# A change to a kernel

A Trainium2 kernel in raw Bass. Each change is traced through the code before it is run; then its result is given, and at the end why.

## The inputs

From the reference program:

~~~python
D_MODEL = 1024
BATCH = 1
SEQ = 256
DEPTH = 1
MIX_WIDTH = D_MODEL
ATT_HEADS = 8
ATT_HEAD_DIM = 64
ATT_W = ATT_HEADS * ATT_HEAD_DIM
ROPE_DIM = ATT_HEAD_DIM // 4
ROPE_THETA = 500000.0
MOBA_BLOCK = 256
MOBA_TOPK = 3
Q_BLOCK = 64
MLSTM_HEADS = 4
MLSTM_QK_DIM = 64
MLSTM_V_DIM = 128
ML_QK_W = MLSTM_HEADS * MLSTM_QK_DIM
ML_V_W = MLSTM_HEADS * MLSTM_V_DIM
MLSTM_CHUNK = 64
D_FF = 4 * D_MODEL
EPS = 1e-6
IN_SPLITS = (ATT_W, ATT_W, ATT_W, ML_QK_W, ML_QK_W, ML_V_W, ML_V_W, MLSTM_HEADS, MLSTM_HEADS)
IN_WIDTH = 3 * ATT_W + 2 * ML_QK_W + 2 * ML_V_W + 2 * MLSTM_HEADS
DEPTH_2 = 2
ATTN_HEADS = 4
HEAD_DIM = 64
ATTN_W = ATTN_HEADS * 2 * HEAD_DIM
ROT_DIM = HEAD_DIM // 4
Q_BLOCK_2 = 128
CONV_W = 512
CONV_K = 31
D_FF_2 = ((int(math.ceil(8 * D_MODEL / 3)) + 255) // 256) * 256
N_BRANCH = 2
Q_OFF = 0
K_OFF = Q_OFF + ATTN_W
V_OFF = K_OFF + ATTN_W
C_OFF = V_OFF + ATTN_W
G_OFF = C_OFF + 2 * CONV_W
N_IN = G_OFF + N_BRANCH * D_MODEL
N_MOD = 6
def setup_inputs(seed=0):
    out = dict(first_inputs(seed))
    for name, value in second_inputs(seed + 1).items():
        if name != "x":
            out[name + "_2"] = value
    return out
def setup_inputs(seed=0):
    import zlib
    import numpy as np
    out = dict(_drawn_inputs(seed))
    spreads = {}
    factors = {'b_igate': 28.357,
     'g_mlstm_out': 3.505,
     'g_mix_post': 3.405,
     'g_mlp_pre': 4.018,
     'g_mlp_post': 4.231,
     'ada_b_2': 3.423,
     'norm1_g_2': 8.0,
     'lambda_q1_2': 6.925,
     'lambda_k1_2': 5.012,
     'subln_g_2': 38.71,
     'dw_conv_b_2': 25.402,
     'conv_ln_g_2': 45.947,
     'conv_ln_b_2': 43.769,
     'norm2_g_2': 8.0,
     'final_g_2': 32.152,
     'lambda_q2_2': 2.698}
    for name, (base, spread) in spreads.items():
        noise = np.random.default_rng([zlib.crc32(name.encode()), seed]).standard_normal(out[name].shape)
        drawn = base * np.exp(spread * noise) if base else spread * noise
        out[name] = __import__('jax').numpy.asarray(drawn.astype(out[name].dtype))
    for name, factor in factors.items():
        out[name] = (out[name] * factor).astype(out[name].dtype)
    return out
~~~

## The kernel

This version passes the check below. Parts that the changes do not touch are left out, as marked.

~~~python
from contextlib import ExitStack
import numpy as np
import concourse.bass as bass
from concourse import mybir
F32 = mybir.dt.float32
F32R = mybir.dt.float32r
I32 = mybir.dt.int32
ALU = mybir.AluOpType
ACT = mybir.ActivationFunctionType
AX = mybir.AxisListType
P = 128
S = 256
TT = S // P
D = 1024
KD = D // P
GF = 512
GT = GF // P
CK = 4
RING = 3
LEAD = 2
EPS = 1e-6
EPS_SUB = 1e-5
QK = 64
# ... lines 24 to 28 left out
TAPS_IN_UNIT = (8, 8, 8, 8, 8, 8, 14, 14)
UNITS = 8
TAPS = 31
WARM = 4
MH = 4
F0 = 32
LAYERS = 2
MODS = 48
ADA_W = D
ADA_T = ADA_W // P
ADA_GROUPS = MODS // ADA_T
ADA_RING = 3
ADA_P = KD
LAMBDA_INIT = [0.8 - 0.6 * float(np.exp(-0.3 * l)) for l in range(LAYERS)]
MAGIC = 1.5 * 2.0 ** 23
# ... lines 44 to 52 stand in the diff
    c[:, C_ID:C_ID + P] = np.eye(P)
    half = QK // 8
# ... lines 55 to 66 stand in the diff
    c[:, C_ADD + 2 * P:C_ADD + 3 * P] = tri
    up = np.where(i[:, None] <= i[None, :], 0.0, -1e30)
    c[:, C_UP:C_UP + P] = up
    c[:, C_UP + 2 * P:C_UP + 3 * P] = up
    return c
class Tally:
# ... lines 73 to 77 left out
    def seen(self, name):
        return self.n.get(name, 0)
class Own:
    def __init__(self, eng, sem, steps):
        self.eng, self.sem, self.steps, self.n, self.last = eng, sem, steps, Tally(), None
    def __call__(self, ins, name=None, value=None):
        name = name or self.steps
        ins.then_inc(self.sem(name), 1)
        self.last = name, value or self.n(name)
        return self.last[1]
    def settle(self):
        self.eng.wait_ge(self.sem(self.last[0]), self.last[1])
def plan(t):
    chunks, groups = [], {}
    def group(name, w, cols, tiles, start=0):
# ... lines 93 to 127 left out
def two_blocks(nc, t, consts, out):
    chunks, groups = plan(t)
# ... lines 130 to 137 left out
    for window, count, share in stages:
# ... lines 139 to 151 left out
    for name, ap, tiles in srcs:
# ... lines 153 to 155 left out
    landed, count = [], [0] * RING
# ... lines 157 to 164 left out
    with ExitStack() as ctx:
        def sb(name, shape, dt=F32, on=ctx):
            return on.enter_context(nc.sbuf_tensor(name, shape, dt))
# ... lines 168 to 170 left out
        def sem(name):
            if name not in sems:
                sems[name] = nc.alloc_semaphore(name)
            return sems[name]
        gate_rows_dram = nc.dram_tensor("gate_rows_dram", [MH, 2 * S], F32).ap()
        mm = ps("mm", [P, 4, GF])
        pa = ps("pa", [P, GF])
        pv = [ps(f"pv{i}", [P, GF]) for i in range(3)]
# ... lines 179 to 183 left out
        cst = sb("cst", [P, C_ALL])
        x = sb("x", [P, KD, S])
        act_hi = sb("act_hi", [P, KD, S], F32R)
        act_lo = sb("act_lo", [P, KD, S], F32R)
        hf = sb("hf", [P, 4, S])
        sq = sb("sq", [P, KD, S])
        rstd = sb("rstd", [P, 2, S])
# ... lines 191 to 198 left out
        nlam = sb("nlam", [P, LAYERS])
        mixA = ExitStack()
        qk1 = sb("qk1", [P, KD, S], on=mixA)
        v1 = sb("v1", [P, TT, GF], on=mixA)
# ... lines 203 to 208 stand in the diff
        wg = sb("wg", [P, KD, F0 + MH], on=mixA)
        att = ExitStack()
        att_hi = sb("att_hi", [P, 4, S], F32R, on=att)
        att_lo = sb("att_lo", [P, 4, S], F32R, on=att)
        att.close()
        hng = sb("hng", [P, KD, S], on=mixA)
# ... lines 215 to 222 left out
        posf = sb("posf", [1, 2 * S], on=start)
# ... lines 224 to 236 left out
        mixB = ExitStack()
        qk2 = sb("qk2", [P, KD, S], on=mixB)
        v2 = sb("v2", [P, TT, GF], on=mixB)
        gates = sb("gates", [P, 16, S], on=mixB)
        cu = sb("cu", [P, GT, S + TAPS - 1], on=mixB)
        cacc = sb("cacc", [P, GT, S], on=mixB)
        csq = sb("csq", [P, GT, S], on=mixB)
        on = sb("on", [P, GT, S], on=mixB)
        sB = sb("sB", [P, 2, 3 * P], on=mixB)
# ... lines 246 to 251 stand in the diff
        last.close()
        u_hi = sb("u_hi", [P, 32, S], F32R)
# ... lines 254 to 260 stand in the diff
            return parT[:, at:at + tiles]
        def banks(name):
            g = groups[name][0]
            return mm[:, 2 * (g % 2):2 * (g % 2) + 2, :]
        def tile_of(src, f):
            return src[:, f // 2, (f % 2) * S:(f % 2) * S + S]
        def freed(name):
            g = groups[name][0]
            return f"group_free{g % 2}", g // 2 + 1
# ... lines 270 to 279 left out
        def _(sp):
            sp.dma_start(cst[:, 0:C_ADD], consts[:, 0:C_ADD]).then_inc(sem("squares_loaded"), 16)
# ... lines 282 to 288 left out
            for c, (nk, parts) in enumerate(chunks):
                while j < pieces and ada_pos[j] + 3 == c:
# ... lines 291 to 293 left out
                    src = t["ada_w_2"][i // ADA_GROUPS, k * P:(k + 1) * P, i % ADA_GROUPS * ADA_W:(i % ADA_GROUPS + 1) * ADA_W]
                    sp.dma_start(ada_raw[:, j % ADA_RING, :], src).then_inc(sem(f"ada_loaded{j % ADA_RING}"), 16)
                    j += 1
                if c >= RING:
                    if whole[c - RING]:
                        sp.wait_ge(sem("mm_done"), c - RING + 1)
                    else:
                        sp.wait_ge(sem("lo_done"), int(splits[c - RING]))
                if c == 2:
                    sp.dma_start(cst[:, C_ADD:], consts[:, C_ADD:]).then_inc(sem("const_loaded"), 16)
                for at, w, src in parts:
                    sp.dma_start(raw[:, c % RING, 0:nk, at:at + w], src).then_inc(sem(f"raw_loaded{c % RING}"), 16)
# ... lines 306 to 312 left out
        def _(pe):
            n = Tally()
            def bank(i):
                used = n.seen(f"bank{i}")
                n(f"bank{i}")
                if used:
                    pe.wait_ge(sem(f"bank{i}_free"), used)
                return pa if i == "a" else pv[i]
            def full(ins, i):
                ins.then_inc(sem(f"bank{i}_full"), 1)
                filled(i)
            def wait(name, by=1):
                pe.wait_ge(sem(name), n(name, by))
# ... lines 326 to 349 left out
            def chunk(name, j, *acts, token_major=False, ready=None, per=1):
# ... lines 351 to 355 left out
                for kk in range(nk):
# ... lines 357 to 372 left out
                    elif not (name in ahead_of_norm and j == len(ids) - 1):
                        ins = tile_products(b0, c % RING, kk, k, range(GT), acts, ends)
                if name in ahead_of_norm and j == len(ids) - 1:
                    for tiles, done in (((0, 1), "half_done"), ((2, 3), None)):
                        for kk in range(nk):
                            if kk == nk - 1 and done is None:
# ... lines 379 to 385 stand in the diff
                        if done:
                            ins.then_inc(sem(done), 1)
                ins.then_inc(sem("mm_done"), 1)
# ... lines 389 to 397 left out
            def product(name, *acts, **kw):
                for j in range(len(groups[name][1])):
                    chunk(name, j, *acts, **kw)
            def sum_squares():
                bank("a")
                for pair in range(KD // 2):
                    wait("sq_ready")
# ... lines 405 to 407 left out
            def token_sums(tiles):
                for k in tiles:
                    for tt in range(TT):
                        ins = pe.matmul(bank("a")[:, tt:tt + 1] if (k, tt) == (0, 0) else pa[:, tt:tt + 1], sq[:, k, tt * P:tt * P + P],
                                        ones[:, 0:1], start=(k == 0 and tt == 0), stop=(k == KD - 1), skip_group_check=True)
                return ins
# ... lines 414 to 421 stand in the diff
                    wait("sq_ready")
# ... lines 423 to 442 stand in the diff
            turned = []
            def turn(p):
                wait("probs_ready")
                b = bank(1)
                turned.append(n.seen("bank1"))
# ... lines 448 to 450 left out
            def apply_v(pt, v, f0, width, r0, last):
                pe.wait_ge(sem("bank1_free"), turned.pop(0))
# ... lines 453 to 462 left out
            for j in range(4):
# ... lines 464 to 466 left out
                b = bank(i)
                for a, k in enumerate((2 * j, 2 * j + 1)):
# ... lines 469 to 484 stand in the diff
            for i in range(LAYERS * GT):
# ... lines 486 to 506 stand in the diff
                q, k = mqk[r, h // 2, :], mqk[r, 2 + h // 2, :]
                pe.matmul(b[:, 0:S], k[:, 0:P], q, start=True, stop=True)
                full(pe.matmul(b[:, S:3 * P], k[:, P:S], q[:, P:S], start=True, stop=True), 0)
            def m_sums(h):
                wait("mweights_ready")
                b = bank(2)
# ... lines 513 to 519 left out
            def out_pieces(half, ks):
                name = ("out", half)
                g, ids = groups[name]
                for k in ks:
# ... lines 524 to 529 left out
                    if kk == CK - 1:
                        ins.then_inc(sem("mm_done"), 1)
            for i in range(UNITS):
# ... lines 533 to 537 left out
                else:
                    out_pieces(0, (0, 1))
                    for g in (3, 4):
                        pe.wait_ge(sem(freed(("in", g))[0]), freed(("in", g))[1])
# ... lines 542 to 544 left out
                if u == 0:
                    pe.wait_ge(sem(freed(("in", 2))[0]), freed(("in", 2))[1])
# ... lines 547 to 569 left out
            for g in range(8):
                product(("up", g), act_hi, act_lo, ready="norm_ready" if g == 0 else None)
                if g == 0:
                    bank("a")
                    wait("sq_added")
# ... lines 575 to 580 left out
            for late in (True, False):
                if late:
                    sum_squares_late(((6, 7),))
                else:
                    sum_squares()
                keep_warm()
            for l in range(LAYERS):
# ... lines 588 to 603 stand in the diff
                    if 0 in ks:
                        begin(name, 0)
                    if half == 0:
                        wait("o_ready")
                    for k in ks:
# ... lines 609 to 619 stand in the diff
                        scores(qk2, i + 1)
                    if i % 2 == 0 and i >= 2:
                        if i == 2:
                            pe.wait_ge(sem(freed((l, "in", 2))[0]), freed((l, "in", 2))[1])
                        apply_v(ptB, v2, (i // 2 - 1) * P, P, 0, True)
                        heads_at.append(filled.seen(2))
                    if i % 2 == 1:
                        turn(pB[:, 1, :])
                    if i % 2 == 1 and i >= 3:
                        head_squares()
# ... lines 630 to 642 stand in the diff
                for half in range(2):
                    chunk((l, "conv", half), 0, csq, ready=None if half else "uc_ready")
                for j in range(2):
                    for half in range(2):
                        chunk((l, "out", half), j, act_hi, act_lo, ready=None if half else "mixed_split", per=2)
                sum_squares_late()
# ... lines 649 to 656 left out
            def turn_output(kh, to):
                wait("outf_ready", GT)
# ... lines 659 to 667 left out
            for tiles in ((4, 5), (6,), (7,)):
                wait("sq_ready")
# ... lines 670 to 673 left out
        def _(act):
            a = Own(act, sem, "act_step")
            n = Tally()
            def wait(name, by=1):
                act.wait_ge(sem(name), n(name, by))
            def full(i):
                wait(f"bank{i}_full")
                return pa if i == "a" else pv[i]
            def split(c):
                if c >= NCH or whole[c]:
                    return
                act.wait_ge(sem(f"raw_loaded{c % RING}"), landed[c])
                if c >= RING:
                    act.wait_ge(sem("mm_done"), c - RING + 1)
                nk = chunks[c][0]
                a(act.activation(hi[:, c % RING, 0:nk, :], raw[:, c % RING, 0:nk, :], ACT.Copy), "hi_done")
            def steps(name):
                for c in groups[name][1]:
                    split(c + LEAD)
            def complete(name):
                act.wait_ge(sem("mm_done"), groups[name][1][-1] + 1)
# ... lines 695 to 721 left out
            def squares_early():
                log_tables()
                for k in (slice(0, 2), slice(2, 4)):
                    wait("x_ready")
                    a(act.activation(sq[:, k, :], x[:, k, :], ACT.Square), "sq_ready")
            def squares_late(name):
                for k in (slice(4, 6), slice(6, 7), slice(7, 8)):
                    if k.stop < KD:
                        wait("x_ready")
# ... lines 731 to 738 stand in the diff
            def high(src, dst, ready, done, scale=1.0):
                wait(ready)
                a(act.activation(dst, src, ACT.Copy, scale=scale), done)
# ... lines 742 to 747 left out
            def take_turned(pt):
                a(act.activation(pt, full(1)[:, 0:3 * P], ACT.Copy), "bank1_free")
            for r, ap, tiles in list(pack.values())[::2]:
                act.dma_start(rows[r:r + tiles, :], ap.rearrange("(r p) -> r p", p=P)).then_inc(sem("params_loaded"), 16)
# ... lines 752 to 768 stand in the diff
            a(act.activation(tabs[:, :, :], tabs[:, :, :], other(ACT.Sin)), "tables_ready")
            split(groups[("in", 1)][1][1] + LEAD)
            evacuate(("in", 1), qk1[:, 4:8, :])
            log_tables()
            split(groups[("in", 2)][1][0] + LEAD)
# ... lines 774 to 844 left out
            def first_squares(stage, gain):
                log_tables()
                src = complete((stage, 0))
# ... lines 848 to 851 left out
            def post_norm(stage):
                wait("half_done")
                src = banks((stage, 1))
# ... lines 855 to 887 left out
            for l in range(LAYERS):
# ... lines 889 to 893 left out
                for part in range(2):
                    name, k = (l, "in", 3 + part), slice(2 * part, 2 * part + 2)
                    steps(name)
                    src = complete(name)
# ... lines 898 to 962 left out
                steps((l, "down", 0))
# ... lines 964 to 973 left out
        def _(pool):
            p = Own(pool, sem, "pool_step")
            for r, ap, tiles in list(pack.values())[1::2]:
                pool.dma_start(rows[r:r + tiles, :], ap.rearrange("(r p) -> r p", p=P)).then_inc(sem("more_params_loaded"), 16)
            pairs = lamr[:].rearrange("o (l c) i d -> o l c i d", c=2)
            for i, name in enumerate(("lambda_q1_2", "lambda_k1_2", "lambda_q2_2", "lambda_k2_2")):
                for l in range(LAYERS):
                    pool.dma_start(pairs[0:1, l, i // 2, i % 2, :], t[name][l:l + 1, :]).then_inc(sem("lam_loaded"), 16)
            p(pool.memset(wg[:, :, :], 0.0))
            p.settle()
# ... lines 984 to 989 stand in the diff
            n = Tally()
            def wait(name, by=1):
                dve.wait_ge(sem(name), n(name, by))
            def full(i):
                wait(f"bank{i}_full")
                return pv[i]
            def link(ins, name=None, value=None):
                v(ins, name, value)
                v.settle()
            def split(c):
                if c >= NCH or whole[c]:
                    return
                dve.wait_ge(sem("hi_done"), int(splits[c]))
                nk = chunks[c][0]
                v(dve.tensor_tensor(lo[:, c % RING, 0:nk, :], raw[:, c % RING, 0:nk, :], hi[:, c % RING, 0:nk, :].bitcast(F32),
                                    ALU.subtract), "lo_done")
            def ada_columns(c):
                if c not in ada_at:
                    return
                l, q = ada_at[c]
                mc = slice(l * MODS + q * ADA_T, l * MODS + (q + 1) * ADA_T)
                link(dve.tensor_tensor(modT[:, mc], full(2)[:, 0:ADA_T], adabT[:, mc], ALU.add), "bank2_free")
# ... lines 1012 to 1027 left out
            def steps(name):
                for c in groups[name][1]:
                    advance(c)
            def complete(name):
                dve.wait_ge(sem("mm_done"), groups[name][1][-1] + 1)
                return banks(name)
            def low(src, d_hi, d_lo, hi_done, done, scale=None, shift=None):
                wait(hi_done)
                h = d_hi.bitcast(F32)
                if scale is not None:
                    ins = dve.scalar_tensor_tensor(out=d_lo, in0=src, scalar=scale, in1=h, op0=ALU.mult, op1=ALU.subtract)
                elif shift is not None:
                    ins = dve.scalar_tensor_tensor(out=d_lo, in0=src, scalar=shift, in1=h, op0=ALU.add, op1=ALU.subtract)
# ... lines 1041 to 1060 stand in the diff
                    w = convw[:, GT * l + k, j:j + 1]
                    src = cu[:, k, j:j + S]
                    name = "conv_done" if j == TAPS - 1 else f"conv_step{k}"
                    if j == 0:
                        v(dve.tensor_scalar(cacc[:, k, :], src, w, pcols(("convb", l))[:, k:k + 1], ALU.mult, ALU.add), name)
                    else:
                        dve.wait_ge(sem(f"conv_step{k}"), v.n.seen(f"conv_step{k}"))
                        v(dve.scalar_tensor_tensor(out=cacc[:, k, :], in0=src, scalar=w, in1=cacc[:, k, :], op0=ALU.mult, op1=ALU.add), name)
                    yield
            def softmax_max(u, s):
                b = full(0)
                i = u % 2
                for q, (lo_, hi_) in enumerate(((0, P), (P, 3 * P))):
                    v(dve.tensor_tensor_reduce(out=s[:, i, lo_:hi_], in0=b[:, lo_:hi_], in1=cst[:, C_ADD + lo_:C_ADD + hi_], scale=-SCALE,
                                               scalar=FAR, op0=ALU.add, op1=ALU.min, accum_out=small[:, 2 + 2 * i + q:3 + 2 * i + q]),
# ... lines 1076 to 1090 stand in the diff
                tmp, r = hf[:, 0, :], hf[:, 1, :]
                link(dve.tensor_scalar(tmp, ang, 1.0 / (2.0 * np.pi), MAGIC, ALU.mult, ALU.add))
                link(dve.tensor_scalar(tmp, tmp, MAGIC, None, ALU.subtract))
                link(dve.scalar_tensor_tensor(out=r, in0=tmp, scalar=-TWO_PI[0], in1=ang, op0=ALU.mult, op1=ALU.add))
                link(dve.scalar_tensor_tensor(out=r, in0=tmp, scalar=-TWO_PI[1], in1=r, op0=ALU.mult, op1=ALU.add))
                link(dve.scalar_tensor_tensor(out=r, in0=tmp, scalar=-TWO_PI[2], in1=r, op0=ALU.mult, op1=ALU.add))
                link(dve.tensor_scalar(tabs[:, i, 0:S], r, BEFORE_PI, -BEFORE_PI, ALU.min, ALU.max))
                link(dve.scalar_tensor_tensor(out=r, in0=tabs[:, i, 0:S], scalar=-1.0, in1=tabs[:, i, 0:S], op0=ALU.mult, op1=ALU.max))
                link(dve.tensor_scalar(tabs[:, i, S:2 * S], r, -1.0, PI / 2, ALU.mult, ALU.add), "angles_ready" if i else None)
            v(dve.memset(small[:, 0:1], EPS))
            v(dve.memset(small[:, 1:2], EPS_SUB), "eps_ready")
            for j in range(4):
                i = 2 * (j % 2)
                b = full(i)
# ... lines 1105 to 1113 stand in the diff
            v(dve.tensor_copy(parT[:], b[:, 0:NROW]))
# ... lines 1115 to 1122 stand in the diff
            link(dve.tensor_tensor(ca[:, 1, :], ca[:, 0, :], pcols("c"), ALU.mult), "c_ready")
            wait("lam_loaded", 16 * 4 * LAYERS)
            link(dve.tensor_tensor(lamp[0:1, :, :], lamr[0:1, :, 0, :], lamr[0:1, :, 1, :], ALU.mult))
            v(dve.tensor_reduce(lams[0:1, 0:4], lamp[0:1, :, :], AX.X, ALU.add), "lam_dots_ready")
# ... lines 1127 to 1151 stand in the diff
                link(dve.tensor_tensor_scan(gate[:, 4, :], gate[:, 3, :], gate[:, 7, :], 0.0, ALU.add, ALU.add))
                link(dve.tensor_tensor(gate[:, 5, :], gate[:, 0, :], gate[:, 4, :], ALU.subtract))
                link(dve.tensor_tensor_scan(gate[:, 6, :], gate[:, 5, :], gate[:, 5, :], 0.0, ALU.max, ALU.max))
# ... lines 1155 to 1171 left out
            v(dve.tensor_scalar(gate[:, 1, :], b[F0:F0 + MH, 0:S], gbias[F0:F0 + MH, :], None, ALU.add), "bank2_free")
# ... lines 1173 to 1198 left out
            def m_final(h):
# ... lines 1200 to 1203 left out
                if h == 0:
                    dve.wait_ge(sem(freed(("in", 5))[0]), freed(("in", 5))[1])
# ... lines 1206 to 1210 left out
                v(dve.tensor_copy(hf[:, h % 2, :], full(2)[:, 0:S]), "bank2_free")
# ... lines 1212 to 1223 left out
                    link(dve.tensor_copy(acol[:].rearrange("p t h -> p (t h)"), full(0)[:, 0:8]), "bank0_free")
# ... lines 1225 to 1249 left out
            split(groups[("out", 1)][1][0] + LEAD)
            n("bank2_full", MH)
# ... lines 1252 to 1258 stand in the diff
                v(dve.scalar_tensor_tensor(out=hf[:, f, :], in0=tile_of(banks(name), f), scalar=gain[:, k:k + 1], in1=rstd[:, 0, :],
                                           op0=ALU.mult, op1=ALU.mult), *(freed(name) if f == GT - 1 else ()))
            def rooted_pair(pair):
                z = hf[:, 2 * pair:2 * pair + 2, :]
                v(dve.tensor_tensor(z, z, rstd[:, 0:1, :].to_broadcast([P, 2, S]), ALU.mult))
            def add_pair(pair):
# ... lines 1265 to 1267 left out
            def post_norm(stage, gain, low_part=None):
                wait("rstd_ready")
                n("half_done")
                dve.wait_ge(sem(freed((stage, 0))[0]), freed((stage, 0))[1])
# ... lines 1272 to 1294 left out
            wait("sq_ready", 4)
            v(dve.tensor_tensor(sq[:, 0:2, :], sq[:, 0:2, :], sq[:, 2:4, :], ALU.add))
            link(dve.tensor_tensor(sq[:, 4:6, :], sq[:, 4:6, :], sq[:, 6:8, :], ALU.add))
            v(dve.tensor_tensor(sq[:, 0:2, :], sq[:, 0:2, :], sq[:, 4:6, :], ALU.add), "sq_added")
            def relu_up(g):
                src = complete(("up", g)).rearrange("p b (a s) -> p (b a) s", a=2)
# ... lines 1301 to 1323 left out
            def update(name, half, gain):
                src = banks(name)
# ... lines 1326 to 1341 left out
            for l in range(LAYERS):
# ... lines 1343 to 1350 left out
                def gated(part):
                    name, value = freed((l, "in", 3 + part))
                    dve.wait_ge(sem(name), value)
                    k = slice(2 * part, 2 * part + 2)
                    u = cu[:, k, TAPS - 1:]
                    link(dve.scalar_tensor_tensor(out=u, in0=csq[:, k, :], scalar=1.0, in1=u, op0=ALU.add, op1=ALU.mult))
                def taps(count):
                    for _ in range(count):
# ... lines 1359 to 1365 stand in the diff
                    taps(TAPS_AT_IN[i])
                    if i == 2:
                        gated(1)
                softmax_max(0, sB)
                def probs2(i):
# ... lines 1371 to 1374 left out
                    if c:
                        link(dve.tensor_scalar(r, r, nlam[:, l:l + 1], None, ALU.mult))
                        wait("first_scaled", 2)
                        for q, (lo_, hi_) in enumerate(((0, P), (P, 3 * P))):
# ... lines 1379 to 1384 stand in the diff
                                               op0=ALU.mult, op1=ALU.mult), "o_ready")
                def gate_branch(branch, half):
                    at = (8 if branch == "conv" else 0) + 4 * half
                    g = gates[:, at:at + 4, :]
                    link(dve.scalar_tensor_tensor(out=g, in0=g, scalar=1.0, in1=complete((l, branch, half)).rearrange("p b (a s) -> p (b a) s", a=2),
                                                  op0=ALU.add, op1=ALU.mult), *freed((l, branch, half)))
                for i in range(UNITS):
                    name, j = todoB(l)[i]
                    count = TAPS_IN_UNIT[i]
                    taps(count // 2)
                    probs2(i)
                    advance(groups[name][1][j])
                    if i == UNITS - 1:
                        heads_normed(slice(0, 2))
                    taps(count - count // 2)
# ... lines 1400 to 1410 stand in the diff
                    v(dve.scalar_tensor_tensor(out=cacc[:, k, :], in0=cacc[:, k, :], scalar=pcols(("lng", l))[:, k:k + 1], in1=rstd[:, 0, :],
                                               op0=ALU.mult, op1=ALU.mult), "ln_ready")
                for half in range(2):
                    gate_branch("attn", half)
                for half in range(2):
                    steps((l, "conv", half))
# ... lines 1417 to 1430 left out
                for g in range(11):
                    steps((l, "ffn", g))
                    src = complete((l, "ffn", g))
# ... lines 1434 to 1479 left out
~~~

## The check

Each version is built for the chip and then run in the instruction-level simulator with its race detector on. The run must end, and the outputs must be finite and agree with the reference within bounds. A version can fail by a data race, a semaphore race, a deadlock, NaN or inf, wrong values, a read of memory that it has not written, or a refusal by the build. The simulator fills memory that was never written with NaN and refuses most reads of bytes that still belong to an earlier tile. The race detector takes semaphore waits and drains, with what follows from them, as order. Queue order serves between TensorE's matmuls and transposes, except in the row-tile case below; on another engine it does not order a compute instruction's write after an earlier compute instruction's read, whatever the distance. It also counts as data races, when nothing orders them, two engines on one PSUM bank and 32-partition quadrant, reads included; two matmuls from different row tiles of one tiling mode into one bank and quadrant; and two Pool instructions in which different Q7 cores both read or both write the same 16 partitions, the cores being counted from each operand's start partition. A wait on an engine's compute instruction covers its earlier compute instructions. Most reads of SBUF or PSUM bytes last written under another tensor's name are refused, padding included.

## Change 1, to the kernel above

~~~diff
--- before.py
+++ after.py
@@ -44,9 +44,9 @@
 TWO_PI = (6.28125, 0.0019350051879882812, 3.0199157663446332e-07)
 PI = float(np.float32(np.pi))
 BEFORE_PI = 3.1415925
-C_ID, C_ROT, C_ONE = 0, P, 2 * P
-C_ADD, C_UP, C_FREQ = 3 * P, 6 * P, 9 * P
-C_ALL = 9 * P + 1
+C_ID, C_ONE = 0, P
+C_ADD, C_UP, C_FREQ = 2 * P, 5 * P, 8 * P
+C_ALL = 8 * P + 1
 def constants():
     c = np.zeros((P, C_ALL), np.float32)
     i = np.arange(P)
@@ -55,12 +55,8 @@
     freq = 500000.0 ** (-np.arange(0, 2 * half, 2, dtype=np.float32) / np.float32(2 * half))
     for p in range(P):
         d = p % QK
-        if d < half:
-            c[p + half, C_ROT + p] = -1.0
-        elif d < 2 * half:
-            c[p - half, C_ROT + p] = 1.0
         if d < 2 * half:
-            c[p, C_FREQ] = freq[d % half]
+            c[p, C_FREQ] = freq[d % half] * (-1.0 if d < half else 1.0)
     c[:, C_ONE:C_ONE + P] = 1.0
     tri = np.where(i[None, :] <= i[:, None], 0.0, -1e30)
     c[:, C_ADD:C_ADD + P] = tri
@@ -203,6 +199,9 @@
         early = ExitStack()
         xin = sb("xin", [P, TT, D], on=early)
         early.close()
+        swapped = ExitStack()
+        swap1 = sb("swap1", [P, KD, S], on=swapped)
+        swapped.close()
         mqk = sb("mqk", [P, 4, S], on=mixA)
         mv = sb("mv", [P, TT, GF], on=mixA)
         mo = sb("mo", [P, 4, S], on=mixA)
@@ -246,6 +245,7 @@
         pB = sb("pB", [P, 2, 3 * P], on=mixB)
         ptB = sb("ptB", [P, 3 * P], on=mixB)
         hs = sb("hs", [P, ATTN_HEADS, S], on=mixB)
+        swap2 = sb("swap2", [P, KD, S], on=mixB)
         mixB.close()
         last = ExitStack()
         outt = sb("outt", [P, TT, D], on=last)
@@ -254,7 +254,6 @@
         u_lo = sb("u_lo", [P, 32, S], F32R)
         outf = ada_raw[:, 0:2].rearrange("p a (t s) -> p (a t) s", s=S)
         ident = cst[:, C_ID:C_ID + P]
-        rot = cst[:, C_ROT:C_ROT + P]
         ones = cst[:, C_ONE:C_ONE + P]
         def pcols(name):
             at, _, tiles = pack[name]
@@ -379,7 +378,7 @@
                                 if name == last_product:
                                     wait("sq_added")
                                     n("sq_ready", 2)
-                                    token_sums((0, 1))
+                                    token_sums((0,))
                                 else:
                                     sums_of_added()
                             ins = tile_products(b0, c % RING, kk, CK * j + kk, tiles, acts, kk == nk - 1)
@@ -414,8 +413,7 @@
             def sums_of_added():
                 bank("a")
                 wait("sq_added")
-                for k in (0, 1):
-                    pe.matmul(pa[:, 0:S], ones, sq[:, k, :], start=(k == 0), stop=False)
+                pe.matmul(pa[:, 0:S], ones, sq[:, 0, :], start=True, stop=False)
                 n("sq_ready", 2)
             def sum_squares_late(last=((6,), (7,))):
                 for tiles in ((4, 5),) + last:
@@ -423,20 +421,16 @@
                     for k in tiles:
                         ins = pe.matmul(pa[:, 0:S], ones, sq[:, k, :], start=False, stop=(k == KD - 1))
                 full(ins, "a")
-            def keep_warm(count=WARM):
-                if n.seen("bank1"):
-                    pe.wait_ge(sem("bank1_free"), n.seen("bank1"))
+            def keep_warm(count=WARM, i=1):
+                if n.seen(f"bank{i}"):
+                    pe.wait_ge(sem(f"bank{i}_free"), n.seen(f"bank{i}"))
                 for _ in range(count):
-                    pe.matmul(pv[1][:, 0:S], ident, cst[:, C_ID:C_ID + S], start=True, stop=True)
-            def rope(qk, names="qk"):
-                for name in names:
-                    for j in range(2):
-                        i = 2 * j
-                        k = (0 if name == "q" else 4) + 2 * j
-                        full(pe.matmul(bank(i)[:], rot, qk[:, k:k + 2, :], start=True, stop=True), i)
+                    pe.matmul(pv[i][:, 0:S], ident, cst[:, C_ID:C_ID + S], start=True, stop=True)
             def scores(qk, u):
                 b = bank(0)
                 r = slice(QK * (u % 2), QK * (u % 2) + QK)
+                if u == 4:
+                    pe.wait_ge(sem("rope_done"), n.seen("rope_done"))
                 q, k = qk[r, u // 2, :], qk[r, 4 + u // 2, :]
                 pe.matmul(b[:, 0:P], q[:, 0:P], k[:, 0:P], start=True, stop=True)
                 full(pe.matmul(b[:, P:3 * P], q[:, P:S], k, start=True, stop=True), 0)
@@ -469,16 +463,18 @@
                     for tt in range(TT):
                         ins = pe.transpose(b[:, a * S + tt * P:a * S + tt * P + P], xin[:, tt, k * P:(k + 1) * P], ident)
                 full(ins, i)
-            sums_of_added()
-            sum_squares_late(((6, 7),))
             pe.wait_ge(sem("params_loaded"), 16 * (1 + len(srcs[::2])))
             pe.wait_ge(sem("more_params_loaded"), 16 * len(srcs[1::2]))
             b = bank(0)
             pe.transpose(b[:, 0:NROW], rows[0:NROW, :], ident[0:NROW, 0:NROW])
             full(pe.transpose(b[:, P:P + NMOD], adab[0:NMOD, :], ident[0:NMOD, 0:NMOD]), 0)
+            bank("a")
+            wait("sq_added")
+            n("sq_ready", 4)
+            full(pe.matmul(pa[:, 0:S], ones, sq[:, 0, :], start=True, stop=True), "a")
             wait("positions_ready")
-            full(pe.matmul(bank(0)[:], ones[0:1, :], posf[0:1, :], start=True, stop=True), 0)
-            keep_warm()
+            full(pe.matmul(bank(1)[:], ones[0:1, :], posf[0:1, :], start=True, stop=True), 1)
+            keep_warm(1, 2)
             product(("in", 0), act_hi, act_lo, ready="norm_ready")
             pe.wait_ge(sem("conv_weights_loaded"), 32)
             b = bank(2)
@@ -486,21 +482,18 @@
                 ins = pe.transpose(b[:, 32 * i:32 * i + TAPS], cwr[0:TAPS, i // GT, (i % GT) * P:(i % GT + 1) * P], ident[0:TAPS, 0:TAPS])
             full(ins, 2)
             chunk(("in", 1), 0, act_hi, act_lo)
-            pe.wait_ge(sem(freed(("in", 0))[0]), freed(("in", 0))[1])
-            rope(qk1, "q")
             chunk(("in", 1), 1, act_hi, act_lo)
-            pe.wait_ge(sem(freed(("in", 1))[0]), freed(("in", 1))[1])
-            rope(qk1, "k")
-            chunk(("in", 2), 0, act_hi, act_lo, token_major=True)
             wait("lam_ready")
             full(pe.matmul(bank(2)[:, 0:LAYERS], ones[0:1, :], lams[0:1, 8:8 + LAYERS], start=True, stop=True), 2)
-            wait("rope_done", 4)
-            scores(qk1, 0)
+            chunk(("in", 2), 0, act_hi, act_lo, token_major=True)
             pe.wait_ge(sem("gate_weights_loaded"), 64)
             b = bank(2)
             for k in range(KD):
                 ins = pe.matmul(b[0:F0 + MH, 0:S], wg[:, k, :], hng[:, k, :], start=(k == 0), stop=(k == KD - 1))
             full(ins, 2)
+            wait("rope_done", 3)
+            scores(qk1, 0)
+            n("rope_done", 1)
             def m_scores(h):
                 b = bank(0)
                 r = slice(QK * (h % 2), QK * (h % 2) + QK)
@@ -588,16 +581,12 @@
                 product((l, "in", 3), act_hi, act_lo, ready="norm_ready")
                 for g in (4, 0):
                     product((l, "in", g), act_hi, act_lo)
-                chunk((l, "in", 1), 0, act_hi, act_lo)
-                pe.wait_ge(sem(freed((l, "in", 0))[0]), freed((l, "in", 0))[1])
-                rope(qk2, "q")
-                chunk((l, "in", 1), 1, act_hi, act_lo)
-                chunk((l, "in", 2), 0, act_hi, act_lo, token_major=True)
-                pe.wait_ge(sem(freed((l, "in", 1))[0]), freed((l, "in", 1))[1])
-                rope(qk2, "k")
-                chunk((l, "in", 2), 1, act_hi, act_lo, token_major=True)
-                wait("rope_done", 4)
+                product((l, "in", 1), act_hi, act_lo)
+                for j in range(2):
+                    chunk((l, "in", 2), j, act_hi, act_lo, token_major=True)
+                wait("rope_done", 3)
                 scores(qk2, 0)
+                n("rope_done", 1)
                 def heads_out(half, ks):
                     name = (l, "attn", half)
                     g, ids = groups[name]
@@ -609,11 +598,9 @@
                         ins = tile_products(2 * (g % 2), ids[0] % RING, k, k, range(GT), (on,), k == GT - 1)
                     if GT - 1 in ks:
                         ins.then_inc(sem("mm_done"), 1)
-                def mean_of(src, i):
-                    b = bank(i)
-                    for k in range(GT):
-                        ins = pe.matmul(b[:, 0:S], ones, src[:, k, :], start=(k == 0), stop=(k == GT - 1))
-                    full(ins, i)
+                def sum_of(name, src, i):
+                    wait(name)
+                    full(pe.matmul(bank(i)[:, 0:S], ones, src, start=True, stop=True), i)
                 for i in range(UNITS):
                     chunk(*todoB(l)[i], act_hi, act_lo)
                     if i + 1 < UNITS:
@@ -630,13 +617,11 @@
                 heads_out(0, (0, 1))
                 apply_v(ptB, v2, (ATTN_HEADS - 1) * P, P, 0, True)
                 heads_at.append(filled.seen(2))
-                wait("conv_done", GT)
-                mean_of(cacc, 0)
+                sum_of("channels_added", hf[:, 0, :], 0)
                 heads_out(0, (2,))
                 head_squares()
                 heads_out(1, (0,))
-                wait("csq_ready")
-                mean_of(csq, 1)
+                sum_of("csq_added", hf[:, 0, :], 1)
                 heads_out(1, (1, 2))
                 heads_out(0, (3,))
                 heads_out(1, (3,))
@@ -731,8 +716,8 @@
                     else:
                         act.wait_ge(sem(freed(name)[0]), freed(name)[1])
                     a(act.activation(sq[:, k, :], x[:, k, :], ACT.Square), "sq_ready")
-            def high_of_norm(src, shift=None):
-                for k in range(KD):
+            def high_of_norm(src, shift=None, tiles=range(KD)):
+                for k in tiles:
                     wait("hf_ready")
                     bias = shift[:, k:k + 1] if shift is not None else 0.0
                     a(act.activation(act_hi[:, k, :], src(k), ACT.Identity, bias=bias), "norm_hi_ready")
@@ -752,17 +737,20 @@
             act.dma_start(adab[0:NMOD, :], t["ada_b_2"].rearrange("l (r p) -> (l r) p", p=P)).then_inc(sem("params_loaded"), 16)
             for lo_, hi_ in ((0, 16), (16, TAPS)):
                 act.dma_start(cwr[lo_:hi_, :, :], t["dw_conv_w_2"][:, lo_:hi_].rearrange("l j o c -> j (l o) c")).then_inc(sem("conv_weights_loaded"), 16)
+            n("bank1_full")
             squares_of_x("x_tiles_ready")
             split(0)
             wait("eps_ready")
             rstd_from(D, 0, 0)
+            high_of_norm(lambda k: hng[:, k, :], tiles=range(0, 4))
             split(1)
-            high_of_norm(lambda k: hng[:, k, :])
+            high_of_norm(lambda k: hng[:, k, :], tiles=range(4, KD))
+            split(groups[("in", 0)][1][0] + LEAD)
             wait("c_loaded")
             a(act.activation(ca[:, 0, :], pcols("c"), ACT.Exp, scale=-1.0), "c_exp_ready")
             wait("lam_dots_ready")
             a(act.activation(lams[0:1, 4:8], lams[0:1, 0:4], ACT.Exp), "lam_exps_ready")
-            steps(("in", 0))
+            split(groups[("in", 0)][1][1] + LEAD)
             evacuate(("in", 0), qk1[:, 0:4, :])
             split(groups[("in", 1)][1][0] + LEAD)
             wait("angles_ready")
@@ -984,6 +972,25 @@
             for r, col, bias in ((0, 3072, "b_igate"), (F0, 3072 + MH, "b_fgate")):
                 pool.dma_start(wg[:, :, r:r + MH], t["w_in"][0, :, col:col + MH].rearrange("(k p) f -> p k f", p=P)).then_inc(sem("gate_weights_loaded"), 16)
                 pool.dma_start(gbias[r:r + MH, :], t[bias].rearrange("o h -> h o")).then_inc(sem("gate_weights_loaded"), 16)
+            def swap_dims(qk, swap, name):
+                pool.wait_ge(sem(freed(name)[0]), freed(name)[1])
+                g, half = name[-1], QK // 8
+                k = slice(4 * g, 4 * g + 4)
+                for h in range(2):
+                    for dst, src in ((QK * h, QK * h + half), (QK * h + half, QK * h)):
+                        pool.dma_start(swap[dst:dst + half, k, :], qk[src:src + half, k, :]).then_inc(sem(f"swapped{g}"), 16)
+            pool.wait_ge(sem("x_tiles_ready"), 4)
+            p(pool.memset(swap1[:, :, :], 0.0))
+            p.settle()
+            for g in (0, 1):
+                swap_dims(qk1, swap1, ("in", g))
+            for l in range(LAYERS):
+                last = ("down", 1) if l == 0 else (l - 1, "down", 1)
+                pool.wait_ge(sem("mm_done"), groups[last][1][-1] + 1)
+                p(pool.memset(swap2[:, :, :], 0.0))
+                p.settle()
+                for g in (0, 1):
+                    swap_dims(qk2, swap2, (l, "in", g))
         @block.vector
         def _(dve):
             v = Own(dve, sem, "dve_step")
@@ -1041,20 +1048,27 @@
                 else:
                     ins = dve.tensor_tensor(d_lo, src, h, ALU.subtract)
                 v(ins, done)
-            def normalise(gain, slot, dst, shift=None):
+            def normalise(gain, slot, dst, shift=None, between=None):
                 wait("rstd_ready")
                 def low_part(k):
                     low(dst(k), act_hi[:, k, :], act_lo[:, k, :], "norm_hi_ready", "norm_ready",
                         shift=shift[:, k:k + 1] if shift is not None else None)
+                pending = []
                 for k in range(KD):
+                    if between is not None and k == 4:
+                        for j in pending:
+                            low_part(j)
+                        pending = []
+                        between()
                     if k >= 4:
                         v.settle()
                     v(dve.scalar_tensor_tensor(out=dst(k), in0=x[:, k, :], scalar=gain[:, k:k + 1], in1=rstd[:, slot, :],
                                                op0=ALU.mult, op1=ALU.mult), "hf_ready")
-                    if k >= 2:
-                        low_part(k - 2)
-                low_part(KD - 2)
-                low_part(KD - 1)
+                    pending.append(k)
+                    if len(pending) > 2:
+                        low_part(pending.pop(0))
+                for j in pending:
+                    low_part(j)
                 v.settle()
             def conv_work(l):
                 for j, k in [(j, 2 * part + a) for part in range(2) for j in range(TAPS) for a in range(2)]:
@@ -1076,15 +1090,14 @@
                       "bank0_free" if q else None)
                 v.settle()
                 dve.sem_inc(sem("max_ready"), 1)
-            def rope(qk, blk, names="qk"):
+            def rope(qk, swap, blk, names):
+                wait(f"swapped{'qk'.index(names)}", 64)
                 for j in [j for j in range(4) if "qqkk"[j] in names]:
-                    i = 2 * (j % 2)
-                    b = full(i)
                     z = hf[:, 0:2, :]
                     k = slice(2 * j, 2 * j + 2)
                     sn = tabs[:, blk, 0:S].unsqueeze(1).to_broadcast([P, 2, S])
                     cs = tabs[:, blk, S:2 * S].unsqueeze(1).to_broadcast([P, 2, S])
-                    v(dve.tensor_tensor(z, b[:].rearrange("p (a s) -> p a s", a=2), sn, ALU.mult), f"bank{i}_free")
+                    v(dve.tensor_tensor(z, swap[:, k, :], sn, ALU.mult))
                     link(dve.tensor_tensor(qk[:, k, :], qk[:, k, :], cs, ALU.mult))
                     link(dve.tensor_tensor(qk[:, k, :], qk[:, k, :], z, ALU.add), "rope_done")
             def reduce_angles(i, ang):
@@ -1105,9 +1118,11 @@
                 v(dve.tensor_copy(x[:, 2 * j:2 * j + 2, :], b[:].rearrange("p (a s) -> p a s", a=2)), f"bank{i}_free")
                 v.settle()
                 dve.sem_inc(sem("x_tiles_ready"), 1)
-            wait("sq_ready", 2)
-            v(dve.tensor_tensor(sq[:, 0:2, :], sq[:, 0:2, :], sq[:, 2:4, :], ALU.add), "sq_added")
-            n("sq_ready", 2)
+            wait("sq_ready", 1)
+            for pair in range(1, KD // 2):
+                wait("sq_ready")
+                link(dve.tensor_tensor(sq[:, 0:2, :], sq[:, 0:2, :], sq[:, 2 * pair:2 * pair + 2, :], ALU.add))
+            v(dve.tensor_tensor(sq[:, 0, :], sq[:, 0, :], sq[:, 1, :], ALU.add), "sq_added")
             wait("pos_loaded", 32)
             v(dve.tensor_copy(posf[0:1, :], posi[0:1, :]), "positions_ready")
             b = full(0)
@@ -1115,8 +1130,8 @@
             link(dve.tensor_copy(adabT[:], b[:, P:P + NMOD]), "bank0_free")
             dve.sem_inc(sem("c_loaded"), 1)
             split(0)
-            normalise(pcols("g_mix_pre"), 0, lambda k: hng[:, k, :])
-            split(1)
+            normalise(pcols("g_mix_pre"), 0, lambda k: hng[:, k, :], between=lambda: split(1))
+            split(groups[("in", 0)][1][0] + LEAD)
             wait("c_exp_ready")
             link(dve.tensor_scalar(ca[:, 0, :], ca[:, 0, :], 1.0, None, ALU.add))
             link(dve.reciprocal(ca[:, 0, :], ca[:, 0, :]))
@@ -1127,25 +1142,28 @@
             v(dve.tensor_scalar(cols[:, 32:36], pcols("g_mlstm"), 0.5, None, ALU.mult))
             for l in range(LAYERS):
                 v(dve.tensor_scalar(cols[:, 36 + l:37 + l], pcols(("subln", l)), 1.0 - LAMBDA_INIT[l], None, ALU.mult))
-            steps(("in", 0))
+            for c in groups[("in", 0)][1]:
+                ada_columns(c - 1)
+                if c != groups[("in", 0)][1][0]:
+                    split(c + LEAD)
             v(dve.tensor_scalar(convw[:], full(2)[:, 0:32 * LAYERS * GT].rearrange("p (i j) -> p i j", j=32)[:, :, 0:TAPS], 0.5, None, ALU.mult), "bank2_free")
             wait("lam_exps_ready")
             e = lams[0:1, 4:8].rearrange("o (l c) -> o l c", c=2)
             link(dve.tensor_tensor(lams[0:1, 8:10], e[:, :, 1], e[:, :, 0], ALU.subtract))
             link(dve.tensor_scalar(lams[0:1, 8:9], lams[0:1, 8:9], -LAMBDA_INIT[0], None, ALU.add))
             v(dve.tensor_scalar(lams[0:1, 9:10], lams[0:1, 9:10], -LAMBDA_INIT[1], None, ALU.add), "lam_ready")
-            b = full(0)
+            b = full(1)
             dve.wait_ge(sem("const_loaded"), 16)
-            link(dve.tensor_scalar(hf[:, 2:4, :], b[:].rearrange("p (a s) -> p a s", a=2), cst[:, C_FREQ:C_FREQ + 1], None, ALU.mult), "bank0_free")
+            link(dve.tensor_scalar(hf[:, 2:4, :], b[:].rearrange("p (a s) -> p a s", a=2), cst[:, C_FREQ:C_FREQ + 1], None, ALU.mult), "bank1_free")
             reduce_angles(0, hf[:, 2, :])
             reduce_angles(1, hf[:, 3, :])
             advance(groups[("in", 1)][1][0])
             wait("tables_ready")
-            rope(qk1, 0, "q")
+            rope(qk1, swap1, 0, "q")
             advance(groups[("in", 1)][1][1])
-            rope(qk1, 0, "k")
+            link(dve.tensor_copy(nlam[:], full(2)[:, 0:LAYERS]), "bank2_free")
             advance(groups[("in", 2)][1][0])
-            link(dve.tensor_copy(nlam[:], full(2)[:, 0:LAYERS]), "bank2_free")
+            rope(qk1, swap1, 0, "k")
             def gate_rows():
                 wait("softplus_ready")
                 link(dve.scalar_tensor_tensor(out=gate[:, 3, :], in0=gate[:, 1, :], scalar=0.0, in1=gate[:, 2, :], op0=ALU.min, op1=ALU.subtract))
@@ -1252,7 +1270,8 @@
             v.n("bank2_free", MH)
             def add_squares(rest):
                 wait("sq_ready", 2)
-                v(dve.tensor_tensor(sq[:, 0:2, :], sq[:, 0:2, :], sq[:, 2:4, :], ALU.add), "sq_added")
+                link(dve.tensor_tensor(sq[:, 0:2, :], sq[:, 0:2, :], sq[:, 2:4, :], ALU.add))
+                v(dve.tensor_tensor(sq[:, 0, :], sq[:, 0, :], sq[:, 1, :], ALU.add), "sq_added")
                 n("sq_ready", rest)
             def scaled_tile(stage, gain, k):
                 name, f = (stage, 1), k % GT
@@ -1359,7 +1378,7 @@
                         next(conv, None)
                 for i, c in enumerate(sum((groups[(l, "in", g)][1] for g in (4, 0, 1, 2)), [])):
                     if i in (5, 7):
-                        rope(qk2, 1, "q" if i == 5 else "k")
+                        rope(qk2, swap2, 1, "q" if i == 5 else "k")
                     advance(c)
                     if i == 0:
                         gated(0)
@@ -1379,6 +1398,10 @@
                             pc = pB[:, c, lo_:hi_]
                             v(dve.scalar_tensor_tensor(out=pc, in0=pc, scalar=r[:, q:q + 1], in1=pB[:, 0, lo_:hi_], op0=ALU.mult, op1=ALU.add),
                               "probs_ready" if q else None)
+                def add_channels(src, name):
+                    v.settle()
+                    link(dve.tensor_tensor(hf[:, 0:2, :], src[:, 0:2, :], src[:, 2:4, :], ALU.add))
+                    v(dve.tensor_tensor(hf[:, 0, :], hf[:, 0, :], hf[:, 1, :], ALU.add), name)
                 def heads_normed(h):
                     wait("heads_ready")
                     v(dve.scalar_tensor_tensor(out=on[:, h, :], in0=on[:, h, :], scalar=cols[:, 36 + l:37 + l], in1=hs[:, h, :],
@@ -1400,11 +1423,14 @@
                     if i + 1 < UNITS:
                         softmax_max(i + 1, sB)
                 taps(GT * TAPS)
+                add_channels(cacc, "channels_added")
                 heads_normed(2)
                 n("bank2_full", ATTN_HEADS)
                 v.n("bank2_free", ATTN_HEADS)
                 link(dve.tensor_scalar(hf[:, 2, :], full(0)[:, 0:S], 1.0 / GF, None, ALU.mult), "bank0_free")
                 link(dve.tensor_tensor(cacc[:], cacc[:], hf[:, 2:3, :].to_broadcast([P, GT, S]), ALU.subtract), "centred")
+                wait("csq_ready")
+                add_channels(csq, "csq_added")
                 heads_normed(3)
                 wait("rstd_ready")
                 for k in range(GT):
~~~

### Trace

Step 1. Hunks in order.
- Constants: C_ROT and its matrix are removed. C_ADD=256, C_UP=640, C_FREQ=1024. Frequency is negated for d<8.
- swap1 (8 KiB) is laid where xin was, under mqk and mv. swap2 (8 KiB) ends mixB. The name rot goes.
- PE: token_sums((0,)), and sums_of_added uses one tile. keep_warm takes a bank. PE rope is removed. scores waits rope_done at u==4.
- PE start: one square sum in bank "a", positions move to bank 1, and the lam and gate matmuls are reordered. Layers wait rope_done by 3. mean_of becomes sum_of on hf[:,0].
- ACT: n("bank1_full") is added, high_of_norm comes in two parts, and split(2) is earlier.
- Pool: memsets and swap DMAs on swapped0/swapped1.
- DVE: normalise gains between, rope reads swap, sq is summed to one tile, positions use full(1), nlam moves, add_channels is new.

Step 2. Is the rotation the same? The old product gave out[p] = -qk[p+8] for d<8 and qk[p-8] for 8≤d<16. The DMAs `swap[dst:dst+half] <- qk[src:src+half]` use (0,8), (8,0), (64,72), (72,64), which give the unsigned values. A negative frequency negates r, hence the sine. The cosine goes through max(-r, r), so it keeps its sign. Rows with d≥16 have frequency 0, sine 0 and swap 0 from the memset, so no NaN enters. The values agree.

Step 3. Are the constants loaded before use? The first DMA covers cst 0:256, identity and ones. keep_warm reads 0:256. C_FREQ=1024 is the last of 1025 columns and is behind const_loaded. The old rot matrix has no printed reader left.

Step 4. swap1 against xin. PE transposes xin in four rounds. DVE copies each result, settles and increments x_tiles_ready. Pool waits for 4, so all xin reads are over. The memset settles before the DMAs. `pool.wait_ge(sem(freed(name)[0]), ...)` with group_free0≥1 and group_free1≥1 is the wait that PE rope used for qk1, so the evacuated data is there. Four DMAs give 64, and DVE waits the full 64. The cumulative waits of 64, 128 and 192 match three rounds. Only DMAs of one batch count toward each wait, and a later batch follows the mm_done chain.

Step 5. Can mqk or mv be written over swap1 before rope's last read? PE passes rope_done≥3 before scores(qk1,0), so swap tiles 0 to 5 are read. Tiles 6 and 7 lie under mv's second half. scores(qk1,1) takes bank 0 again, which needs the bank0_free of softmax_max(0). That DVE work comes behind the last rope. The exact mv evacuation lines are left out, but it belongs to a later product than mqk's.

Step 6. Is waiting for three ropes enough? The order is q01, q23, k01, k23. Units 0 to 3 read tiles 0, 1, 4 and 5, all done at 3. Unit 4 waits n.seen: 4 in the first block, then 8 and 12. Each wait is 3 more on top of the previous 4: 7, then 11. The counts agree.

Step 7. swap2's place. mixB before it: 8192+4096+16384+4576+3·4096+2·3072+1536+4096 = 57312 bytes. With 8192 it is 65504. u_hi and u_lo take 65536 from an opening that appears to be the same stack base, so growth stays under them. Pool waits for the last down chunk's mm_done before the memset, so PE has read u. The DVE reads of the previous layer's swap2 precede that layer's scores from unit 4 on and so its down product.

Step 8. Layer ropes. The chunk list is groups 4, 0, 1, 2. Rope q at i=5 needs the group 0 evacuation, whose chunks are indices 2 and 3. Rope k at i=7 needs chunks 4 and 5, whose splits DVE made at i=2 and 3. No cycle appears.

Step 9. The first norm. sq_ready reaches 4: DVE waits 1, 2, 3, 4 with linked adds, then sq_added. PE skips 4 and multiplies tile 0, start and stop both true. In normalise, four tiles are written, lows 0 and 1 go out at k=2 and 3, and 2 and 3 are drained before between(). ACT does highs 0 to 3 and then split(1), which raises hi_done to 2, and DVE's split(1) waits for it. Then both go on with tiles 4 to 7. Without between, lows fall where they did, so hf's four-slot reuse keeps its settle. split(2) is made once on each engine.

Step 10. Squares of x later. add_squares links the pair sum, then writes tile 0 with sq_added. token_sums((0,)) starts at (0,0), and later tiles continue. No sum is lost. The 1294 block still leaves two tiles for PE lines left out and is untouched.

Step 11. Bank 2 order. PE: conv transposes, lam, gates. DVE: convw, nlam, then the gate read. nlam now precedes advance(in 2, 0), and PE's lam now precedes that chunk. An ada column finishing on chunk ("in",1) 1 would swap the order, but ada_at is left out.

Step 12. Bank 1. PE fills it for positions, DVE frees it once, and ACT skips with n("bank1_full"). PE's n.seen counts both, and turned holds totals. keep_warm(1, 2) waits bank2_free for everything seen. DVE's link waits bank1_free≥1, its own first. On ACT, a.n("bank1_free") does not count DVE's increment, and no skip is printed. Would an a.settle() right after a bank1_free instruction be one short and pass early? take_turned prints no settle. The consumer of the csq sum in bank 1 (ACT, to judge by rstd_ready) is left out, so this stays open and is the chief risk.

Step 13. Conv sums. add_channels settles, links, and writes hf[:,0] with channels_added. PE reads it into bank 0. DVE rewrites hf[:,0:2] only after full(0) and csq_ready, so PE's read is over. Both DVE operands are SBUF at partition 0. Is there a hang? heads_normed(2) needs squares that PE issued in unit 7. PE's heads_out(0,(2,)) needs that norm. PE's csq_added wait comes after head_squares for head 3, and DVE's add waits only on ACT's squares. It closes.

Step 14. Weighing. No printed line yields a fault. The riskiest new access is DVE's read of swap1, closed by `wait(f"swapped{...}", 64)` with x_tiles_ready and freed before it. If the forecast fails, the likely cause is the ACT bank1_free tally, as a data race between a logarithm and its exponential. The forecast is a pass, with moderate confidence.

Verdict before the run: it passes the check (chance of passing: 60 in 100).

### Result

The version failed with a data race.

~~~text
RaceCondition: Single-core race (core 0)
READ(rstd) without proper synchronization with prior op WRITE(rstd) which is Activation instruction #291, but this READ is only synchronized with Activation instructions through #289.
Prior Instruction I-9770 : ACT Activation wait:S[bank1_full]>=14 out=[dt.float32@rstd_set:[[512, 128], [1, 256]]] in=[dt.float32@pv1_set:[[512, 128], [1, 256]], dt.float32@small_set+1:[[24, 128], [1, 1]], 0.001953125, 0] func=ActivationFunctionType.Ln  update:S[bank1_free]++1
Current Instruction I-9772 : ACT Activation wait:S[bank1_free]>=13 out=[dt.float32@rstd_set:[[512, 128], [1, 256]]] in=[dt.float32@rstd_set:[[512, 128], [1, 256]], 0, -0.5, 0] func=ActivationFunctionType.Exp  update:S[rstd_ready]++1
~~~

## Trying a fix

Step 12 found it; step 14 named its form. I-9770, the logarithm, waits `bank1_full` for 14 and frees bank 1 fourteenth; I-9772, the exponential, waits `bank1_free` for only 13. `a.n` must count DVE's position release beside the skipped full. DVE's own wait for 1 is right.

~~~diff
--- before.py
+++ after.py
@@ -739,4 +739,5 @@
                 act.dma_start(cwr[lo_:hi_, :, :], t["dw_conv_w_2"][:, lo_:hi_].rearrange("l j o c -> j (l o) c")).then_inc(sem("conv_weights_loaded"), 16)
             n("bank1_full")
+            a.n("bank1_free")
             squares_of_x("x_tiles_ready")
             split(0)
~~~

With the extra count ACT's fourteenth release is expected as 14, so the exponential waits for its logarithm, and every later settle on bank 1 rises by one too. No increment or fill changes. DVE's release comes before `angles_ready`, which ACT awaits before its printed bank 1 work, so no new deadlock should arise. What remains is a fault in the second layer or the last norm that this race hid; the traced orders there look closed. Chance of passing: 87 in 100.

The patched version passed the check.

The run confirms that the race ends once ACT's tally also counts DVE's release, and that no further fault stops the check; the patched version was not run on a chip. One phrase written before the run is off by one: the fourteenth release of the bank is ACT's thirteenth, since the first is DVE's. The patch cures the fault: each later ACT settle on `bank1_free` asks for the increment of its own instruction and nothing beyond it. It gives up no part of the change, and the printed code shows no other place to mend.

## Why change 1 failed

Unless a value is handed in, `settle` waits for the number that the engine's own tally gave its last instruction, so the tally has to count every increment of that semaphore that comes ahead of that instruction's own, another engine's too. An increment ordered after the wait need not be counted. That follows from `Own` in the kernel's code. Before the change the positions went through bank 0, and at the printed places DVE raised no `bank1_free`, so ACT's count and the semaphore agreed.

The Trainium skill's VectorE page measured stale same-engine reads on DVE and, for a ScalarE accumulator output used as the next scale, on ACT. A chip would likely be harmed too, though this exact pair was not run.

The trace in hindsight. Step 12 reached the place and stopped. It wrote that `a.n("bank1_free")` "does not count DVE's increment, and no skip is printed", asked whether a settle would be "one short and pass early", then left it open. Step 14 named the kind of pair, a logarithm and its exponential, yet forecast a pass, which could hold only if no ACT settle that matters follows a `bank1_free` increment.

Printed code pointed the other way. `settle` waits on `self.last[1]`, here a private tally. Where another engine frees bank 2, the passing code adjusts both of DVE's tallies: `n("bank2_full", MH)` goes with `v.n("bank2_free", MH)`. The change added only the first half, `n("bank1_full")`.

The csq sum goes to bank 1 and DVE afterwards waits `rstd_ready`, which suggested that ACT makes that result from the bank. The ACT lines are left out, but the message shows them: a Ln reads `pv1` with scale 0.001953125, which is 1/512, and the Exp reads the `rstd` it wrote. The observation that `take_turned` prints no settle did not cover this user. The other counts rechecked hold: 57312 and 65504 bytes, and `rope_done` at 3, 7 and 11.

To carry over. When a change lets another engine increment a semaphore ahead of the self-waits of an engine that tracks its value in its own tally, check that the tally is advanced as well as the matching wait count. Otherwise each later self-wait on it asks for too few increments and can pass before its own instruction is done.
